# Re-interleaving of the RWKV first-pass schedule strings (ORDER1) and the engine that zeroes the block tiles

A Trainium2 kernel in Tile, reviewed for correctness before it was run.

## The reference

~~~python
import math
import jax
import jax.numpy as jnp
from jax import lax
import numpy as np
D_MODEL = 1024
BATCH = 1
SEQ = 512
DEPTH = 2
N_MIXERS = 4
EPS = 1e-6
MACARON_W = 0.5
D_FF = 2816
ROPE_BASE = 10000.0
REL_BUCKETS = 32
REL_MAX_DIST = 128
MLA_HEADS = 16
MLA_Q_RANK = 384
MLA_KV_RANK = 256
MLA_NOPE = 64
MLA_ROPE = 32
MLA_V = 64
MLA_Q_BLOCK = 128
RWKV_HEAD = 64
RWKV_HEADS = D_MODEL // RWKV_HEAD
RWKV_DECAY_LORA = 64
RWKV_A_LORA = 64
RWKV_GATE_LORA = 160
RWKV_GN_EPS = 64e-5
MOBA_HEADS = 16
MOBA_HEAD_DIM = D_MODEL // MOBA_HEADS
MOBA_BLOCK = 256
MOBA_TOPK = 3
MOBA_Q_CHUNK = 32
RET_HEADS = 4
RET_DK = D_MODEL // RET_HEADS
RET_DV = 2 * D_MODEL // RET_HEADS
RET_CHUNK = 128
RET_GN_EPS = 1e-5
kernel_name = 'hybrid_mla_rwkv7_moba_retnet_macaron_adaln'
def _rmsnorm(x, g):
    xf = x.astype(jnp.float32)
    y = xf * lax.rsqrt(jnp.mean(xf * xf, axis=-1, keepdims=True) + EPS)
    return (y * g.astype(jnp.float32)).astype(x.dtype)
def _modulate(x, g, shift, scale):
    return _rmsnorm(x, g) * (1 + scale[:, None, :]) + shift[:, None, :]
def _groupnorm_heads(y, w, b, eps):
    B, S, H, N = y.shape
    yf = y.astype(jnp.float32)
    mu = jnp.mean(yf, axis=-1, keepdims=True)
    var = jnp.mean(jnp.square(yf - mu), axis=-1, keepdims=True)
    yn = ((yf - mu) * lax.rsqrt(var + eps)).reshape(B, S, H * N)
    return yn * w.astype(jnp.float32) + b.astype(jnp.float32)
def _swiglu(h, w_in, w_out):
    gt, up = jnp.split(h @ w_in, 2, axis=-1)
    return (jax.nn.silu(gt) * up) @ w_out
def _rope_tables(seq, dim):
    inv = ROPE_BASE ** (-jnp.arange(0, dim, 2, dtype=jnp.float32) / dim)
    ang = jnp.arange(seq, dtype=jnp.float32)[:, None] * inv[None, :]
    return jnp.cos(ang), jnp.sin(ang)
def _apply_rope(x, cos, sin):
    half = x.shape[-1] // 2
    x1 = x[..., :half].astype(jnp.float32)
    x2 = x[..., half:].astype(jnp.float32)
    c = cos[None, :, None, :]
    s = sin[None, :, None, :]
    return jnp.concatenate([x1 * c - x2 * s, x1 * s + x2 * c], axis=-1).astype(x.dtype)
def _t5_bucket(dist):
    n = jnp.maximum(dist, 0)
    max_exact = REL_BUCKETS // 2
    nf = jnp.maximum(n, max_exact).astype(jnp.float32)
    large = max_exact + (jnp.log(nf / max_exact) / math.log(REL_MAX_DIST / max_exact)
                         * (REL_BUCKETS - max_exact)).astype(jnp.int32)
    large = jnp.minimum(large, REL_BUCKETS - 1)
    return jnp.where(n < max_exact, n, large)
def _dense_causal_attention(q, k, v):
    B, S, H, dq = q.shape
    dv = v.shape[-1]
    nq = S // MLA_Q_BLOCK
    qb = q.reshape(B, nq, MLA_Q_BLOCK, H, dq).transpose(1, 0, 3, 2, 4)
    kpos = jnp.arange(S)
    def one_block(args):
        qi, bi = args
        s = jnp.einsum('bhqd,bkhd->bhqk', qi, k).astype(jnp.float32)
        qpos = bi * MLA_Q_BLOCK + jnp.arange(MLA_Q_BLOCK)
        s = jnp.where(kpos[None, :] <= qpos[:, None], s, -jnp.inf)
        p = jax.nn.softmax(s, axis=-1).astype(v.dtype)
        return jnp.einsum('bhqk,bkhd->bqhd', p, v)
    o = lax.map(one_block, (qb, jnp.arange(nq)))
    return o.transpose(1, 0, 2, 3, 4).reshape(B, S, H * dv)
def _mla_mixer(h, w_in, q_norm, w_uq, kv_norm, w_ukv, w_out):
    B, S, _ = h.shape
    H = MLA_HEADS
    cq, ckv, k_rope = jnp.split(h @ w_in, [MLA_Q_RANK, MLA_Q_RANK + MLA_KV_RANK], axis=-1)
    q = (_rmsnorm(cq, q_norm) @ w_uq).reshape(B, S, H, MLA_NOPE + MLA_ROPE)
    kv = (_rmsnorm(ckv, kv_norm) @ w_ukv).reshape(B, S, H, MLA_NOPE + MLA_V)
    cos, sin = _rope_tables(S, MLA_ROPE)
    q = jnp.concatenate([q[..., :MLA_NOPE], _apply_rope(q[..., MLA_NOPE:], cos, sin)], axis=-1)
    k_rope = jnp.broadcast_to(_apply_rope(k_rope[:, :, None, :], cos, sin), (B, S, H, MLA_ROPE))
    k = jnp.concatenate([kv[..., :MLA_NOPE], k_rope], axis=-1)
    v = kv[..., MLA_NOPE:]
    o = _dense_causal_attention(q * (MLA_NOPE + MLA_ROPE) ** -0.5, k, v)
    return o @ w_out
def _rwkv7_mixer(h, mu, w_rkv, w0, wd1, wd2, a0, wa1, wa2, wg1, wg2, k_k, k_a, r_k, gn_w, gn_b, w_out):
    B, S, D = h.shape
    H, N = RWKV_HEADS, RWKV_HEAD
    xx = jnp.pad(h, ((0, 0), (1, 0), (0, 0)))[:, :-1] - h
    xs = h[:, :, None, :] + xx[:, :, None, :] * mu
    rkv = jnp.einsum('bsnd,nde->bsne', xs[:, :, :3], w_rkv)
    r, k, v = rkv[:, :, 0], rkv[:, :, 1], rkv[:, :, 2]
    xw, xa, xg = xs[:, :, 3], xs[:, :, 4], xs[:, :, 5]
    w = -jax.nn.softplus(-(w0 + jnp.tanh(xw @ wd1) @ wd2)) - 0.5
    decay = jnp.exp(-jnp.exp(w.astype(jnp.float32)))
    a = jax.nn.sigmoid((a0 + (xa @ wa1) @ wa2).astype(jnp.float32))
    g = jax.nn.sigmoid(xg @ wg1) @ wg2
    kk = (k * k_k).astype(jnp.float32).reshape(B, S, H, N)
    kk = kk / jnp.maximum(jnp.sqrt(jnp.sum(kk * kk, axis=-1, keepdims=True)), 1e-12)
    k_mod = k.astype(jnp.float32) * (1 + (a - 1) * k_a.astype(jnp.float32))
    def heads(t):
        return t.astype(jnp.float32).reshape(B, S, H, N)
    r_h, k_h, v_h, a_h, w_h = heads(r), heads(k_mod), heads(v), heads(a), heads(decay)
    def tm(t):
        return t.transpose(1, 0, 2, 3)
    def step(state, inp):
        r_t, w_t, k_t, v_t, ka_t, kb_t = inp
        sa = jnp.einsum('bhvk,bhk->bhv', state, ka_t)
        state = (state * w_t[:, :, None, :] + sa[..., None] * kb_t[:, :, None, :]
                 + v_t[..., None] * k_t[:, :, None, :])
        return state, jnp.einsum('bhvk,bhk->bhv', state, r_t)
    state0 = jnp.zeros((B, H, N, N), jnp.float32)
    _, y = lax.scan(step, state0, (tm(r_h), tm(w_h), tm(k_h), tm(v_h), tm(-kk), tm(kk * a_h)))
    y = y.transpose(1, 0, 2, 3)
    yn = _groupnorm_heads(y, gn_w, gn_b, RWKV_GN_EPS)
    bonus = (jnp.sum(r_h * k_h * r_k.astype(jnp.float32), axis=-1, keepdims=True) * v_h).reshape(B, S, D)
    return ((yn + bonus) * g.astype(jnp.float32)).astype(h.dtype) @ w_out
def _moba_mixer(h, w_in, rel_table, w_out):
    B, S, _ = h.shape
    H, dh, BLK, QC = MOBA_HEADS, MOBA_HEAD_DIM, MOBA_BLOCK, MOBA_Q_CHUNK
    qkv = (h @ w_in).reshape(B, S, 3, H, dh)
    q = qkv[:, :, 0].transpose(0, 2, 1, 3) * dh ** -0.5
    k = qkv[:, :, 1].transpose(0, 2, 1, 3)
    v = qkv[:, :, 2].transpose(0, 2, 1, 3)
    nb = -(-S // BLK)
    K = min(MOBA_TOPK, nb)
    pad = nb * BLK - S
    kb = jnp.pad(k, ((0, 0), (0, 0), (0, pad), (0, 0))).reshape(B, H, nb, BLK, dh)
    vb = jnp.pad(v, ((0, 0), (0, 0), (0, pad), (0, 0))).reshape(B, H, nb, BLK, dh)
    kmean = jnp.mean(kb.astype(jnp.float32), axis=3)
    table_t = rel_table.astype(jnp.float32).T
    nc = S // QC
    qc = q.reshape(B, H, nc, QC, dh).transpose(2, 0, 1, 3, 4)
    b_ix = jnp.arange(B)[:, None, None, None]
    h_ix = jnp.arange(H)[None, :, None, None]
    blk_ids = jnp.arange(nb)
    offs = jnp.arange(BLK)
    def chunk(args):
        qi, ci = args
        start = ci * QC
        qpos = start + jnp.arange(QC)
        own = start // BLK
        gate = jnp.einsum('bhqd,bhnd->bhqn', qi.astype(jnp.float32), kmean)
        gate = jnp.where(blk_ids < own, gate, -jnp.inf)
        top_s, top_i = lax.top_k(gate, K)
        valid = jnp.isfinite(top_s)
        k_sel = kb[b_ix, h_ix, top_i]
        v_sel = vb[b_ix, h_ix, top_i]
        pos_sel = top_i[..., None] * BLK + offs
        bias_sel = table_t[h_ix[..., None], _t5_bucket(qpos[:, None, None] - pos_sel)]
        s_sel = jnp.einsum('bhqd,bhqjkd->bhqjk', qi, k_sel).astype(jnp.float32) + bias_sel
        s_sel = jnp.where(valid[..., None], s_sel, -jnp.inf).reshape(B, H, QC, K * BLK)
        k_own = lax.dynamic_index_in_dim(kb, own, axis=2, keepdims=False)
        v_own = lax.dynamic_index_in_dim(vb, own, axis=2, keepdims=False)
        dist_own = qpos[:, None] - (own * BLK + offs)[None, :]
        s_own = jnp.einsum('bhqd,bhkd->bhqk', qi, k_own).astype(jnp.float32) + table_t[:, _t5_bucket(dist_own)]
        s_own = jnp.where(dist_own >= 0, s_own, -jnp.inf)
        p = jax.nn.softmax(jnp.concatenate([s_sel, s_own], axis=-1), axis=-1).astype(v.dtype)
        p_sel = p[..., :K * BLK].reshape(B, H, QC, K, BLK)
        p_own = p[..., K * BLK:]
        return (jnp.einsum('bhqjk,bhqjkd->bhqd', p_sel, v_sel)
                + jnp.einsum('bhqk,bhkd->bhqd', p_own, v_own))
    o = lax.map(chunk, (qc, jnp.arange(nc)))
    o = o.transpose(1, 0, 3, 2, 4).reshape(B, S, H * dh)
    return o @ w_out
def _retnet_mixer(h, w_in, gn_w, gn_b, w_out):
    B, S, D = h.shape
    H, DK, DV, C = RET_HEADS, RET_DK, RET_DV, RET_CHUNK
    q, k, v, g = jnp.split(h @ w_in, [D, 2 * D, 4 * D], axis=-1)
    cos, sin = _rope_tables(S, DK)
    q = _apply_rope(q.reshape(B, S, H, DK), cos, sin).astype(jnp.float32)
    k = _apply_rope(k.reshape(B, S, H, DK) * DK ** -0.5, cos, sin).astype(jnp.float32)
    v = v.reshape(B, S, H, DV).astype(jnp.float32)
    log_gamma = jnp.log1p(-jnp.exp2(-5.0 - jnp.arange(H, dtype=jnp.float32)))
    idx = jnp.arange(C, dtype=jnp.float32)
    diff = idx[:, None] - idx[None, :]
    dmask = jnp.where(diff >= 0, jnp.exp(jnp.maximum(diff, 0.0)[None] * log_gamma[:, None, None]), 0.0)
    zeta = jnp.exp((C - 1 - idx)[None, :] * log_gamma[:, None])
    xi = jnp.exp((idx + 1)[None, :] * log_gamma[:, None])
    gamma_c = jnp.exp(C * log_gamma)
    nc = S // C
    def chunks(t):
        return t.reshape(B, nc, C, H, t.shape[-1]).transpose(1, 0, 3, 2, 4)
    def step(R, inp):
        qc, kc, vc = inp
        inner = jnp.einsum('bhnd,bhmd->bhnm', qc, kc) * dmask
        o = (jnp.einsum('bhnm,bhme->bhne', inner, vc)
             + jnp.einsum('bhnd,bhde->bhne', qc, R) * xi[None, :, :, None])
        R = gamma_c[None, :, None, None] * R + jnp.einsum('bhmd,hm,bhme->bhde', kc, zeta, vc)
        return R, o
    R0 = jnp.zeros((B, H, DK, DV), jnp.float32)
    _, o = lax.scan(step, R0, (chunks(q), chunks(k), chunks(v)))
    o = o.transpose(1, 0, 3, 2, 4).reshape(B, S, H, DV)
    yn = _groupnorm_heads(o, gn_w, gn_b, RET_GN_EPS)
    return (jax.nn.silu(g.astype(jnp.float32)) * yn).astype(h.dtype) @ w_out
def setup_inputs(seed: int = 0) -> dict:
    key = jax.random.key(seed)
    ks = iter(jax.random.split(key, 48))
    f32 = jnp.float32
    def nrm(shape, scale):
        return scale * jax.random.normal(next(ks), shape, f32)
    def uni(shape, lo, hi):
        return jax.random.uniform(next(ks), shape, f32, lo, hi)
    D = D_MODEL
    n_mla, n_rwkv, n_moba, n_ret = [len(range(m, DEPTH, N_MIXERS)) for m in range(N_MIXERS)]
    gate_offset = jnp.zeros((3,), f32).at[2].set(1.0)
    return {
        'x': nrm((BATCH, SEQ, D), 1.0),
        'c': nrm((BATCH, D), 1.0),
        'ada_w': nrm((DEPTH, D, 9 * D), 0.2 * D ** -0.5),
        'ada_b': (nrm((DEPTH, 3, 3, D), 0.02) + gate_offset[None, None, :, None]).reshape(DEPTH, 9 * D),
        'norm_g': 1.0 + nrm((DEPTH, 3, D), 0.05),
        'ffn_w_in': nrm((DEPTH, 2, D, 2 * D_FF), D ** -0.5),
        'ffn_w_out': nrm((DEPTH, 2, D_FF, D), D_FF ** -0.5),
        'final_g': 1.0 + nrm((D,), 0.05),
        'rel_table': nrm((REL_BUCKETS, MOBA_HEADS), 0.5),
        'mla_w_in': nrm((n_mla, D, MLA_Q_RANK + MLA_KV_RANK + MLA_ROPE), D ** -0.5),
        'mla_q_norm': 1.0 + nrm((n_mla, MLA_Q_RANK), 0.05),
        'mla_w_uq': nrm((n_mla, MLA_Q_RANK, MLA_HEADS * (MLA_NOPE + MLA_ROPE)), MLA_Q_RANK ** -0.5),
        'mla_kv_norm': 1.0 + nrm((n_mla, MLA_KV_RANK), 0.05),
        'mla_w_ukv': nrm((n_mla, MLA_KV_RANK, MLA_HEADS * (MLA_NOPE + MLA_V)), MLA_KV_RANK ** -0.5),
        'mla_w_out': nrm((n_mla, MLA_HEADS * MLA_V, D), (MLA_HEADS * MLA_V) ** -0.5),
        'rwkv_mu': uni((n_rwkv, 6, D), 0.0, 1.0),
        'rwkv_w_rkv': nrm((n_rwkv, 3, D, D), D ** -0.5),
        'rwkv_w0': uni((n_rwkv, D), -6.5, -1.5),
        'rwkv_wd1': nrm((n_rwkv, D, RWKV_DECAY_LORA), D ** -0.5),
        'rwkv_wd2': nrm((n_rwkv, RWKV_DECAY_LORA, D), 0.5 * RWKV_DECAY_LORA ** -0.5),
        'rwkv_a0': nrm((n_rwkv, D), 0.1),
        'rwkv_wa1': nrm((n_rwkv, D, RWKV_A_LORA), D ** -0.5),
        'rwkv_wa2': nrm((n_rwkv, RWKV_A_LORA, D), RWKV_A_LORA ** -0.5),
        'rwkv_wg1': nrm((n_rwkv, D, RWKV_GATE_LORA), D ** -0.5),
        'rwkv_wg2': nrm((n_rwkv, RWKV_GATE_LORA, D), RWKV_GATE_LORA ** -0.5),
        'rwkv_k_k': 0.85 + nrm((n_rwkv, D), 0.05),
        'rwkv_k_a': 1.0 + nrm((n_rwkv, D), 0.05),
        'rwkv_r_k': nrm((n_rwkv, RWKV_HEADS, RWKV_HEAD), 0.1),
        'rwkv_gn_w': 1.0 + nrm((n_rwkv, D), 0.05),
        'rwkv_gn_b': nrm((n_rwkv, D), 0.02),
        'rwkv_w_out': nrm((n_rwkv, D, D), D ** -0.5),
        'moba_w_in': nrm((n_moba, D, 3 * D), D ** -0.5),
        'moba_w_out': nrm((n_moba, D, D), D ** -0.5),
        'ret_w_in': nrm((n_ret, D, 6 * D), D ** -0.5),
        'ret_gn_w': 1.0 + nrm((n_ret, 2 * D), 0.05),
        'ret_gn_b': nrm((n_ret, 2 * D), 0.02),
        'ret_w_out': nrm((n_ret, 2 * D, D), (2 * D) ** -0.5),
    }
def reference(x, c, ada_w, ada_b, norm_g, ffn_w_in, ffn_w_out, final_g, rel_table,
              mla_w_in, mla_q_norm, mla_w_uq, mla_kv_norm, mla_w_ukv, mla_w_out,
              rwkv_mu, rwkv_w_rkv, rwkv_w0, rwkv_wd1, rwkv_wd2, rwkv_a0, rwkv_wa1, rwkv_wa2,
              rwkv_wg1, rwkv_wg2, rwkv_k_k, rwkv_k_a, rwkv_r_k, rwkv_gn_w, rwkv_gn_b, rwkv_w_out,
              moba_w_in, moba_w_out, ret_w_in, ret_gn_w, ret_gn_b, ret_w_out):
    B = x.shape[0]
    c_act = jax.nn.silu(c)
    for i in range(DEPTH):
        mods = (c_act @ ada_w[i] + ada_b[i]).reshape(B, 3, 3, D_MODEL)
        h = _modulate(x, norm_g[i, 0], mods[:, 0, 0], mods[:, 0, 1])
        x = x + MACARON_W * mods[:, 0, 2][:, None, :] * _swiglu(h, ffn_w_in[i, 0], ffn_w_out[i, 0])
        h = _modulate(x, norm_g[i, 1], mods[:, 1, 0], mods[:, 1, 1])
        kind, j = i % N_MIXERS, i // N_MIXERS
        if kind == 0:
            y = _mla_mixer(h, mla_w_in[j], mla_q_norm[j], mla_w_uq[j], mla_kv_norm[j], mla_w_ukv[j], mla_w_out[j])
        elif kind == 1:
            y = _rwkv7_mixer(h, rwkv_mu[j], rwkv_w_rkv[j], rwkv_w0[j], rwkv_wd1[j], rwkv_wd2[j], rwkv_a0[j],
                             rwkv_wa1[j], rwkv_wa2[j], rwkv_wg1[j], rwkv_wg2[j], rwkv_k_k[j], rwkv_k_a[j],
                             rwkv_r_k[j], rwkv_gn_w[j], rwkv_gn_b[j], rwkv_w_out[j])
        elif kind == 2:
            y = _moba_mixer(h, moba_w_in[j], rel_table, moba_w_out[j])
        else:
            y = _retnet_mixer(h, ret_w_in[j], ret_gn_w[j], ret_gn_b[j], ret_w_out[j])
        x = x + mods[:, 1, 2][:, None, :] * y
        h = _modulate(x, norm_g[i, 2], mods[:, 2, 0], mods[:, 2, 1])
        x = x + MACARON_W * mods[:, 2, 2][:, None, :] * _swiglu(h, ffn_w_in[i, 1], ffn_w_out[i, 1])
    return _rmsnorm(x, final_g)
_drawn_inputs = setup_inputs
def setup_inputs(seed=0):
    import zlib
    import numpy as np
    out = dict(_drawn_inputs(seed))
    spreads = {}
    factors = {'mla_q_norm': 6.148,
     'mla_kv_norm': 3.437,
     'rwkv_wd1': 5.061,
     'rwkv_wd2': 4.999,
     'rwkv_a0': 3.709,
     'rwkv_gn_w': 8.082,
     'rwkv_gn_b': 20.651,
     'rwkv_k_k': 3.536}
    for name, (base, spread) in spreads.items():
        noise = np.random.default_rng([zlib.crc32(name.encode()), seed]).standard_normal(out[name].shape)
        drawn = base * np.exp(spread * noise) if base else spread * noise
        out[name] = jnp.asarray(drawn.astype(out[name].dtype))
    for name, factor in factors.items():
        out[name] = (out[name] * factor).astype(out[name].dtype)
    return out
~~~

## The kernel before

This version passed the check below.

Parts that the change does not touch are left out, as marked.

~~~python
import itertools
from contextlib import ExitStack
import numpy as np
import concourse.bass as bass
import concourse.tile as tile
from concourse import mybir
from concourse._compat import with_exitstack
F32 = mybir.dt.float32
F32R = mybir.dt.float32r
BF16 = mybir.dt.bfloat16
I32 = mybir.dt.int32
AF = mybir.ActivationFunctionType
ALU = mybir.AluOpType
AX = mybir.AxisListType
P = 128
S = 512
SH = S // 2
D = 1024
KT = D // P
NF = 22
NH = 11
NS = 4
GROUPS = (0, 3), (3, 7), (7, 8)
ORDER1 = {0: "kvfvfvkf", 1: "kvfgvfgvkggf", 6: "kvfgvfgkggfz", 7: "AfvggfvgBgfti", 8: "gvgvP0g1Tv0gv1010vCD01"}
ORDER2 = ("0", "1", "0e", "1e", "0e", "e1", "e0", "1e", "0", "1e", "0e", "1", "0e", "", "1", "")
NP = 8
KS = 4
THREE = (0, 0), (0, 1), (1, 0)
EPS = 1e-6
TAGS = {"t": 22, "u": 4, "s": 18, "k": 2, "A": 2, "B": 2, "C": 2, "D": 2}
MLA_ORDER = "sesreqkrvqsvsevqrevrqvvqwovv", "ssleveqvqrrsvqvservqveqrkkvov"
HALF = (slice(0, SH), slice(SH, S))
class _Norm:
    def __init__(self, kern, l, s, kind, tail, srcs=()):
        self.srcs, self.w = srcs, []
        self.k, self.kind, self.tail, self.acc, self.first = kern, kind, tail, None, None
        self.ready, self.sq, self.parts = 0, {}, {0: [], 1: []}
        if kind == "final":
            self.A, self.B = kern.final_g, None
        else:
            kern.mods_until(kern.AB, (l, s))
            self.A, self.B = kern.AB[l, s]
        self.h = None
    def pre(self, k):
        kern, nc = self.k, self.k.nc
        sq = kern.t("sq")
        nc.scalar.activation(sq, kern.x[k], AF.Square)
        if self.acc is None:
            self.acc = sq
        else:
            nc.gpsimd.tensor_tensor(self.acc, self.acc, sq, op=ALU.add)
    def square(self, k, hf):
        if hf == 0:
            self.sq[k] = self.k.t("sqh")
        sq = self.sq[k][:, HALF[hf]]
        self.k.nc.scalar.activation(sq, self.k.x[k][:, HALF[hf]], AF.Square)
        if k == self.tail[-1]:
            self.parts[hf].append(sq)
        else:
            acc = self.acc[:, HALF[hf]]
            self.k.nc.gpsimd.tensor_tensor(acc, acc, sq, op=ALU.add)
    def half(self, hf):
        for k in self.tail:
            self.square(k, hf)
        self.sums(hf)
        self.scale(hf)
    def sums(self, hf):
        self.r = self.k.rstd([self.acc[:, HALF[hf]]] + self.parts[hf], D, 2)
    def scale(self, hf):
        kern, nc = self.k, self.k.nc
        if self.h is None:
            self.h = [kern.hl("h", "t") if self.kind == "split" else kern.t("o", F32) for k in range(KT)]
        hs = HALF[hf]
        rb = kern.rows(self.r, 2)
        for k in range(KT):
            x = kern.x[k][:, hs]
            if self.kind == "final":
                o = self.h[k][:, hs]
                nc.vector.scalar_tensor_tensor(o, x, self.A[:, k:k + 1], rb, op0=ALU.mult, op1=ALU.mult)
                (nc.sync, nc.scalar)[k % 2 * hf].dma_start(kern.out[k, :, hs], o)
                continue
            t = kern.t("hn")[:, :SH]
            nc.vector.scalar_tensor_tensor(t, x, self.A[:, k:k + 1], rb, op0=ALU.mult, op1=ALU.mult)
            b = self.B[:, k:k + 1]
            hi, lo = self.h[k]
            nc.scalar.activation(hi[:, hs], t, AF.Identity, bias=b)
            nc.vector.scalar_tensor_tensor(lo[:, hs], t, b, hi[:, hs], op0=ALU.add, op1=ALU.subtract)
    def mixed(self, hf):
        kern, nc = self.k, self.k.nc
        if self.h is None:
            pairs = [kern.t2("h", F32, "t") for _ in range(KT // 2)]
            self.h = [pairs[k // 2][:, k % 2] for k in range(KT)]
            pairs = [kern.t2("xx", F32, "t") for _ in range(KT // 2)]
            self.xx = [pairs[k // 2][:, k % 2] for k in range(KT)]
            self.xs = [kern.hl("xs", "t" if k < 3 else "s") for k in range(KT)]
        hs = HALF[hf]
        b = max(hs.start, 1)
        ps = kern.rows(self.r, 2)
        rb = kern.t("rb")[:, :SH]
        nc.scalar.activation(rb, ps, AF.Copy)
        yield
        m = {}
        for i in range(KT + 4):
            if i < KT:
                h, xx, x = self.h[i], self.xx[i], kern.x[i][:, hs]
                t = kern.t("hn")[:, :SH]
                nc.vector.tensor_tensor(t, x, rb, op=ALU.mult)
                nc.scalar.activation(h[:, hs], t, AF.Identity, scale=self.A[:, i:i + 1], bias=self.B[:, i:i + 1])
                nc.gpsimd.tensor_tensor(xx[:, b:hs.stop], h[:, b - 1:hs.stop - 1], h[:, b:hs.stop], op=ALU.subtract)
                if hf == 0:
                    nc.gpsimd.tensor_scalar(xx[:, 0:1], h[:, 0:1], -1.0, None, op0=ALU.mult)
                yield
            if 3 <= i < KT + 3:
                k = i - 3
                if k % 2 == 0:
                    two = kern.t("xm")
                m[k] = two[:, HALF[k % 2]]
                nc.vector.scalar_tensor_tensor(m[k], self.xx[k][:, hs], kern.mu[:, 0, k:k + 1], self.h[k][:, hs],
                                               op0=ALU.mult, op1=ALU.add)
                nc.scalar.activation(self.xs[k][0][:, hs], m[k], AF.Copy)
                yield
            if i >= 4:
                hi, lo = self.xs[i - 4]
                nc.vector.tensor_tensor(lo[:, hs], m[i - 4], hi[:, hs], op=ALU.subtract)
                self.ready = i - 3
                yield
    def mix(self, n, k, t, pool=False):
        nc, mu = self.k.nc, self.k.mu[:, n, k:k + 1]
        if pool:
            nc.scalar.activation(t, self.xx[k], AF.Copy, scale=mu)
            nc.gpsimd.tensor_tensor(t, t, self.h[k], op=ALU.add)
        else:
            nc.vector.scalar_tensor_tensor(t, self.xx[k], mu, self.h[k], op0=ALU.mult, op1=ALU.add)
class _Engine:
    def __init__(self, tc, engine, after=None):
        self.tc, self.engine, self.after = tc, engine, after
    def __getattr__(self, name):
        op = getattr(self.engine, name)
        def call(*args, **kw):
            self.tc.keep_in_program_order(op(*args, **kw))
            if self.after:
                self.after()
        return call
class _InOrder:
    def __init__(self, tc, after):
        self.nc = tc.nc
        self.tensor, self.scalar, self.gpsimd = (_Engine(tc, getattr(tc.nc, e)) for e in ("tensor", "scalar", "gpsimd"))
        self.vector = _Engine(tc, tc.nc.vector, after)
    def __getattr__(self, name):
        return getattr(self.nc, name)
class _Weights:
    def __init__(self, kern, srcs):
        self.k, self.srcs, self.raw, self.ready = kern, list(srcs), [], []
        for _ in range(3):
            self.load()
    def load(self):
        if self.srcs:
            src, n = self.srcs.pop(0)
            self.raw.append((self.k.wraw(src.rearrange("p (k f) -> p k f", f=P), n), n))
    def split(self):
        if self.raw:
            self.ready.append(self.k.wsplit(*self.raw.pop(0)))
            self.load()
    def get(self):
        return self.ready.pop(0)
class _Kernel:
    def __init__(self, ctx, tc, a, out):
        self.tc, self.nc, self.a, self.out = tc, tc.nc, a, out
        self.const = ctx.enter_context(tc.tile_pool(name="const", bufs=1))
        self.gp = ctx.enter_context(tc.tile_pool(name="gp", bufs=1))
        self.wp = ctx.enter_context(tc.tile_pool(name="wp", bufs=1))
        self.sm = ctx.enter_context(tc.tile_pool(name="sm", bufs=4))
        self.dp = ctx.enter_context(tc.tile_pool(name="dp", bufs=1, space=bass.MemoryType.DRAM))
        self.pp = ctx.enter_context(tc.tile_pool(name="pp", bufs=1, space=bass.MemoryType.PSUM))
        self.n = 0
        self.filler = iter(())
    def t(self, name, dt=F32):
        self.n += 1
        return self.gp.tile([P, S], dt, name=f"{name}_{self.n}", tag="s", bufs=TAGS["s"])
    def t2(self, name, dt=F32, tag="t"):
        self.n += 1
        return self.gp.tile([P, 2, S], dt, name=f"{name}_{self.n}", tag=tag, bufs=TAGS[tag])
    def hl(self, name, tag="t"):
        if tag == "s":
            return self.t(name + "h", F32R), self.t(name + "l", F32R)
        t = self.t2(name, F32R, tag)
        return t[:, 0], t[:, 1]
    def ps(self, name, tag):
        self.n += 1
        return self.pp.tile([P, S], F32, name=f"{name}_{self.n}", tag=tag, bufs=TAGS[tag])
    def small(self, name, shape, dt=F32, bufs=4):
        self.n += 1
        return self.sm.tile(list(shape), dt, name=f"{name}_{self.n}", tag=name, bufs=bufs)
    def dram(self, name, shape):
        return self.dp.tile(list(shape), F32, name=name)
    def wraw(self, src, n):
        self.n += 1
        raw = self.wp.tile([P, 8, P], F32, name=f"wraw_{self.n}", tag="wraw", bufs=3)
        self.nc.sync.dma_start(raw[:, :n], src)
# ... lines 200 to 206 left out
    def whigh(self, raw, n):
        wh = self.wp.tile([P, 8, P], F32R, name=f"wh_{self.n}", tag="wh", bufs=3)
        wl = self.wp.tile([P, 8, P], F32R, name=f"wl_{self.n}", tag="wl", bufs=3)
# ... lines 210 to 289 left out
    def mod_steps(self, l, s, part):
        nc = self.nc
        j0, j1 = (0, 16) if part == 0 else (16, 24)
        m = self.const.tile([P, j1 - j0], F32, name=f"mod_{l}_{s}_{part}")
# ... lines 294 to 301 left out
        if part == 0:
            A = self.const.tile([P, KT], F32, name=f"A_{l}_{s}")
# ... lines 304 to 310 left out
    def pump(self, n=1):
        for _ in range(n):
            if next(self.mod_work, self) is self:
                break
    def mods_until(self, done, key):
        while key not in done:
            next(self.mod_work)
    def add_x(self, m, ps, g, sl=slice(0, S)):
        x = self.x[m][:, sl]
        self.nc.vector.scalar_tensor_tensor(x, ps[:, sl], g[:, m:m + 1], x, op0=ALU.mult, op1=ALU.add)
    def down(self, chunks, act, key, nxt=None, tail=(), pump=1, tags="ABC"):
        self.mods_until(self.gate, key)
        g = self.gate[key]
        total = sum(n for _, n in chunks(0))
        def tile_of(m, sl):
# ... lines 326 to 362 left out
    def tail_in_order(self, chunks, act, g, total, nxt, tail):
# ... lines 364 to 367 left out
        W = nxt.W = _Weights(self, chunks(m)[::-1] + [(w, KT) for w in rest])
# ... lines 369 to 451 left out
    def mla(self, norm, nxt):
        nc, a = self.nc, self.a
        H = 16
# ... lines 455 to 493 left out
        NB = 2
# ... lines 495 to 565 left out
        V = {}
# ... lines 567 to 586 left out
        def scores(hd):
# ... lines 588 to 614 left out
            def scales():
                for qt in reversed(range(4)):
                    rc, pt = self.small("rc", [P, 1], bufs=8), prob[hd][qt]
                    nc.vector.reciprocal(rc, sm[qt])
                    nc.gpsimd.tensor_tensor(pt, pt, rc.to_broadcast([P, (qt + 1) * P]), op=ALU.mult)
                    yield
            return products(), exps(), scales()
# ... lines 622 to 705 left out
    def rwkv(self, norm, nxt):
        nc, a = self.nc, self.a
        c = self.const
        vec = c.tile([P, 7, KT], F32, name="rw_vec")
        nc.sync.dma_start(vec, a["rwkv_vec"])
        k_k, k_a, r_k, gn_w, gn_b = (vec[:, i] for i in range(5))
        cm = c.tile([P, 6, P], F32, name="rw_cm")
# ... lines 713 to 715 left out
        hsel = c.tile([P, 2], F32, name="rw_hsel")
        nc.sync.dma_start(hsel, a["rwkv_hsel"])
        rest = c.tile([P, KT], F32, name="rw_rest")
# ... lines 719 to 788 left out
        def ones_ext():
            hi, lo = self.hl("l", "t")
            free.gpsimd.memset(hi[64:P].bitcast(F32), 1.0)
            free.gpsimd.memset(lo[64:P].bitcast(F32), 0.0)
            return hi, lo
        def low(n, x, do):
# ... lines 795 to 860 left out
            nc.scalar.activation(av[m], p, AF.Sigmoid)
        ard = self.dram("ard", (KT, P, 2 * S))
        rd = self.dram("rd", (KT, P, S))
        kd = self.dram("kd", (KT, P, S))
        rkd = self.dram("rkd", (KT, P, S))
        du = self.dram("du", (3, 64, 2, 32, 32))
        dl = self.dram("dl", (3, 64, 32, 32))
        dt = self.dram("dt", (3, 64, 2, 32, 32))
        dlo = self.dram("dlo", (3, 64, 32, 32))
        gc = {}
        def spread(src8, scale=1.0):
            ex = self.t("ex")
            nc.scalar.activation(ex.rearrange("p (h f) -> p h f", h=8), src8.unsqueeze(2).to_broadcast([P, 8, 64]),
                                 AF.Copy, scale=scale)
            return ex
        def units(t):
            return t.rearrange("p a (c f) -> p (a c) f", f=P)
        e8 = lambda t: t.rearrange("p (c f) -> p c f", c=8)
        def turned(src, dst):
            for i in range(4):
                q = slice(i * P, (i + 1) * P)
                tr(dst[:, q], src[:, q], self.ident)
        def head_sums(src, dst, mm=nc.tensor.matmul):
            for i in range(4):
                mm(dst[:, 2 * i:2 * i + 2], src[:, i * P:(i + 1) * P], hsel, start=True, stop=True)
        Bbs = [units(self.t2("Bb")) for _ in range(2)]
        for t in Bbs:
            nc.gpsimd.memset(t, 0.0)
        class Pair:
            pass
        pairs = {m: Pair() for m in range(KT)}
        def values():
            v = None
            for m in range(KT):
                ps = self.ps("pr", "A")
                w = W.get()
                W.split()
                products(ps, w, xs, range(4))
                yield
                if m:
                    values_turned(m - 1, v)
                products(ps, w, xs, range(4, 6))
                yield
                products(ps, w, xs, range(6, 8))
                v = self.t("v")
                nc.scalar.activation(v, ps, AF.Copy)
                nc.sync.dma_start(vd[m], v)
                yield
            values_turned(m, v)
            yield
        def values_turned(m, v):
            tm = self.t("tm").rearrange("p (i h f) -> p i h f", i=4, h=2)
            token_major(v, tm, "D")
            nc.sync.dma_start(vtd[m].rearrange("(i p) f -> p i f", p=P), tm.rearrange("p i h f -> p i (h f)"))
        def keys(m):
            f = pairs[m]
            f.kf = self.t("kf")
            nc.sync.dma_start(f.kf, kfd[m])
            yield
            f.kk, f.sq = self.t("kk"), self.t("sq")
            nc.scalar.activation(f.kk, f.kf, AF.Copy, scale=k_k[:, m:m + 1])
            nc.scalar.activation(f.sq, f.kk, AF.Square)
            yield
        def feat(m):
            f, col = pairs[m], slice(m, m + 1)
            ss = self.ps("ss", "B")
            head_sums(f.sq, ss, mm)
            cum = self.ps("cum", "B")
            for tt in range(4):
                mm(cum[:, tt * P:(tt + 1) * P], sig[m // 4][tt][:, (m % 4) * P:(m % 4 + 1) * P], tri,
                   start=True, stop=True)
            v8 = self.small("v8", [P, 8])
            nc.vector.tensor_scalar(v8, ss[:, 0:8], 1e-24, None, op0=ALU.max)
            f.G, f.Gi, f.km = self.t("G"), self.t("Gi"), self.t("km")
            nc.scalar.activation(f.G, cum, AF.Exp)
            nc.scalar.activation(f.Gi, cum, AF.Exp, scale=-1.0)
            nc.scalar.activation(f.km, av[m], AF.Identity, scale=k_a[:, col], bias=rest[:, col])
            ex = spread(self.rsqrt(v8, 8), -1.0)
            gc[m] = self.small("gc", [P, 8], bufs=8)
            nc.vector.tensor_copy(gc[m], e8(f.G)[:, :, 63])
            f.AR, ag = self.t2("AR"), self.t("ag")
            nc.gpsimd.tensor_tensor(ag, av[m], f.Gi, op=ALU.mult)
            nc.gpsimd.tensor_tensor(f.AR[:, 1], rv[m], f.G, op=ALU.mult)
            yield
            nc.vector.tensor_tensor(f.km, f.km, f.kf, op=ALU.mult)
            nc.gpsimd.tensor_tensor(f.kf, rv[m], f.km, op=ALU.mult)
            nc.sync.dma_start(rkd[m], f.kf)
            nc.gpsimd.tensor_tensor(f.km, f.km, f.Gi, op=ALU.mult)
            nc.sync.dma_start(kd[m], f.km)
            yield
            rn = self.ps("rn", "A")
            turned(ex, rn)
            nc.vector.tensor_tensor(f.kk, f.kk, rn, op=ALU.mult)
            nc.vector.scalar_tensor_tensor(f.sq, f.kk, -1.0, ag, op0=ALU.mult, op1=ALU.mult)
            f.Bb = Bbs[m % 2]
            for hh in range(2):
                r = slice(hh * 64, hh * 64 + 64)
                nc.scalar.activation(f.Bb[r, :, r], e8(f.sq)[r], AF.Copy)
            kk8, G8, A8 = e8(f.kk), e8(f.G), e8(f.AR[:, 0])
            nc.gpsimd.tensor_tensor(A8[:, :, 1:64], kk8[:, :, 1:64], G8[:, :, 0:63], op=ALU.mult)
            nc.gpsimd.tensor_copy(A8[:, :, 0:1], kk8[:, :, 0:1])
            nc.sync.dma_start(ard[m].rearrange("p (i f) -> p i f", i=2), f.AR)
            yield
        def gram(m):
            f = pairs[m]
            LT, MB = self.t("LT"), self.t("MB")
            LT8 = e8(LT)
            for hf in range(2):
                cs = slice(hf * 4, hf * 4 + 4)
                gp4 = self.ps("gram", "C").rearrange("p (c f) -> p c f", c=4)
                for c in range(4):
                    mm(gp4[:, c].rearrange("p (i f) -> p i f", i=2), f.Bb[:, hf * 4 + c],
                       f.AR[:, :, (hf * 4 + c) * 64:(hf * 4 + c + 1) * 64], start=True, stop=True)
                nc.vector.tensor_tensor(LT8[:, cs], gp4[:, :, 0:64], bc4(strict, 64), op=ALU.mult)
                nc.vector.tensor_tensor(e8(MB)[:, cs], gp4[:, :, 64:P], bc4(incl, 64), op=ALU.mult)
            g, pl, last = group(m)
            for hh in range(2):
                u = slice(pl * 16 + hh * 8, pl * 16 + hh * 8 + 8)
                for b in range(2):
                    r, q = (slice(i + b * 32, i + b * 32 + 32) for i in (hh * 64, 0))
                    nc.sync.dma_start(du[g, u, b].rearrange("c j t -> j c t"), LT8[r, :, q])
                nc.sync.dma_start(dl[g, u].rearrange("c j t -> j c t"), LT8[hh * 64:hh * 64 + 32, :, 32:64])
            if last:
                inverse[g] = solve(g)
                if g < 2:
                    next(inverse[g])
            nc.sync.dma_start(rd[m], MB)
            yield
            self.n += 1
            bak = self.gp.tile([P, 4, 2, 3, 64], F32, name=f"bak_{self.n}", tag="k", bufs=TAGS["k"])
            token_major(f.km, bak[:, :, :, 2], "D")
            yield
            token_major(f.AR[:, 0], bak[:, :, :, 1], "D")
            yield
            token_major(f.sq, bak[:, :, :, 0], "C")
            for hh in range(2):
                for c2 in range(2):
                    nc.sync.dma_start(bakd[m, hh, :, :, c2],
                                      bak[c2 * 64:c2 * 64 + 64, :, hh].rearrange("j i s f -> j i (s f)"))
            yield
        def group(m):
            g = next(g for g, (b, e) in enumerate(GROUPS) if b <= m < e)
            return g, m - GROUPS[g][0], m == GROUPS[g][1] - 1
        def solve(g):
            square = lambda n, tag="t": self.t2(n, F32, tag).rearrange("p a (i j) -> p (a i) j", j=32)
            units = 16 * (GROUPS[g][1] - GROUPS[g][0])
            n2 = 2 * units
            L, U, T = square("L")[0:units], square("U", "u")[0:n2], square("T", "u")[0:n2]
            nc.gpsimd.memset(T, 0.0)
            nc.gpsimd.memset(T.rearrange("p i j -> p (i j)")[:, 0:1024:33], 1.0)
            nc.sync.dma_start(L, dl[g, 0:units])
            nc.sync.dma_start(U, du[g, 0:units].rearrange("u b j t -> (u b) j t"))
            yield
            tt = (nc.gpsimd if g else nc.vector).tensor_tensor
            for j in range(31):
                n = 31 - j
                w = self.small("w", [P, 256], bufs=2)[0:n2, 0:n * (j + 1)].rearrange("p (i m) -> p i m", i=n)
                tt(w, U[:, j, j + 1:32].unsqueeze(2).to_broadcast([n2, n, j + 1]),
                                        T[:, j, 0:j + 1].unsqueeze(1).to_broadcast([n2, n, j + 1]), op=ALU.mult)
                yield
                t = T[:, j + 1:32, 0:j + 1]
                tt(t, t, w, op=ALU.add)
                if j == 12:
                    Lc = square("Lc")[0:units]
                    nc.scalar.activation(Lc, L.rearrange("p j i -> p i j"), AF.Copy)
                    nc.sync.dma_start(dlo[g, 0:units], Lc)
                if j < 30:
                    yield
            nc.sync.dma_start(dt[g, 0:units].rearrange("u b i j -> (u b) i j"), T)
            yield
        blocks = {}
        def block(name, p, n):
            key = name, p % n
            if key not in blocks:
                blocks[key] = units(self.t2(name))
                nc.gpsimd.memset(blocks[key], 0.0)
            return blocks[key]
        def load(p):
            f = Pair()
            f.Kb, f.VT, f.AT, f.Td, f.Lo = (block(n, p, 3 if n == "VT" else 2) for n in ("Kb", "VT", "AT", "Td", "Lo"))
            f.AR, f.R, f.MK = self.t2("AR"), self.t2("R"), units(self.t2("MK"))
            nc.sync.dma_start(f.AR, ard[p].rearrange("p (i f) -> p i f", i=2))
            for hh in range(2):
                r = slice(hh * 64, hh * 64 + 64)
                nc.sync.dma_start(f.Kb[r, :, r], e8(kd[p])[r])
            return f
        def load_rest(p, f):
            tok = lambda t: t[p].rearrange("(c j) f -> j c f", c=8)
            self.n += 1
            f.bak = self.gp.tile([P, 8, 3, 64], F32, name=f"bak_{self.n}", tag="k", bufs=TAGS["k"])
            nc.sync.dma_start(f.bak.rearrange("p c s f -> p (c s f)"), bakd[p].rearrange("h j i c f -> (h j) (i c f)"))
            nc.sync.dma_start(f.R[:, 0], rd[p])
            for hh in range(2):
                r = slice(hh * 64, hh * 64 + 64)
                nc.sync.dma_start(f.VT[r, :, r], tok(vtd)[:, :, r])
        def place(f):
            copy = lambda dst, src: nc.scalar.activation(dst, src, AF.Copy)
            copy(e8(f.R[:, 1]), f.bak[:, :, 0])
            yield
            copy(f.MK[:, :, 64:P], f.bak[:, :, 2])
            yield
            for hh in range(2):
                r = slice(hh * 64, hh * 64 + 64)
                copy(f.AT[r, :, r], f.bak[r, :, 1])
                yield
        def load_inverse(p, f):
            g, pl, _ = group(p)
            for hh in range(2):
                u = slice(pl * 16 + hh * 8, pl * 16 + hh * 8 + 8)
                for b in range(2):
                    r = slice(hh * 64 + b * 32, hh * 64 + b * 32 + 32)
                    nc.sync.dma_start(f.Td[r, :, r], dt[g, u, b].rearrange("c i j -> i c j"))
                nc.sync.dma_start(f.Lo[hh * 64 + 32:hh * 64 + 64, :, hh * 64:hh * 64 + 32],
                                  dlo[g, u].rearrange("c i j -> i c j"))
        def pre(f):
            AR, Kb, Td, Lo, AT, MK = f.AR, f.Kb, f.Td, f.Lo, f.AT, f.MK
            R = f.R.rearrange("p i (c f) -> p c i f", f=64)
            four = lambda t: t.rearrange("p (c f) -> p c f", c=4)
            def each(w, x, name, tag):
                ps = self.ps(name, tag)
                for c in range(4):
                    mm(ps[:, c * P:(c + 1) * P], w[:, c], x[:, c], start=True, stop=True)
                return ps
            def steps(hf):
                cs, tag = slice(hf * 4, hf * 4 + 4), "C"
                A1, A2, TM, LK, LKT = (self.t(n) for n in ("A1", "A2", "TM", "LK", "LKT"))
                gp4 = four(self.ps("gram2", tag))
                for c in range(4):
                    q = slice((hf * 4 + c) * 64, (hf * 4 + c + 1) * 64)
                    mm(gp4[:, c].rearrange("p (i f) -> p i f", i=2), Kb[:, hf * 4 + c], AR[:, :, q],
                       start=True, stop=True)
                yield
                nc.vector.tensor_tensor(LK.rearrange("p (c h f) -> p c h f", c=4, h=2),
                                        gp4[:, :, 0:64].unsqueeze(2).to_broadcast([P, 4, 2, 64]),
                                        mlak.rearrange("p (h f) -> p h f", h=2).unsqueeze(1)
                                        .to_broadcast([P, 4, 2, 64]), op=ALU.mult)
                nc.vector.tensor_tensor(MK[:, cs, 0:64], gp4[:, :, 64:P], bc4(incl, 64), op=ALU.mult)
                yield
                lt = self.ps("lkt", tag)
                for c in range(4):
                    tr(lt[:, c * P:(c + 1) * P], LK[:, c * P:(c + 1) * P], self.ident)
                yield
                nc.scalar.activation(LKT, lt, AF.Copy)
                yield
                a1 = self.ps("a1", tag)
                for c in range(4):
                    mm(four(a1)[:, c].rearrange("p (i f) -> p i f", i=2), Td[:, hf * 4 + c], R[:, hf * 4 + c],
                       start=True, stop=True)
                yield
                nc.scalar.activation(A1, a1, AF.Copy)
                yield
                a2 = each(Lo[:, cs], four(A1), "a2", tag)
                yield
                nc.scalar.activation(A2, a2, AF.Copy)
                yield
                a3 = each(Td[:, cs], four(A2), "a3", tag)
                yield
                nc.vector.tensor_tensor(TM, a3, A1, op=ALU.add)
                yield
                q1 = four(each(four(LKT), four(TM), "q1", tag))
                yield
                nc.vector.tensor_tensor(MK[:, cs], q1, MK[:, cs], op=ALU.add)
                yield
                q2 = four(each(AT[:, cs], four(TM), "q2", tag))
                yield
                nc.vector.tensor_tensor(R[:, cs, 0], q2[:, :, 0:64],
                                        AR[:, 1, HALF[hf]].rearrange("p (c f) -> p c f", c=4), op=ALU.add)
                nc.vector.tensor_tensor(R[:, cs, 1], q2[:, :, 64:P], bc4(eye, 64), op=ALU.add)
                yield
            return [steps(hf) for hf in range(2)]
        def chain(p, f):
            f.y = self.t("y")
            ST = None
            for hf in range(2):
                ys = self.ps("ys", "A")
                for ci in range(4):
                    c = hf * 4 + ci
                    q, qs = slice(ci * P, (ci + 1) * P), slice(ci * P + 64, ci * P + P)
                    mm(ys[:, q], f.VT[:, c], f.MK[:, c], start=True, stop=c == 0)
                    if c:
                        mm(ys[:, q].rearrange("p (i f) -> p i f", i=2), ST, f.R[:, :, c * 64:(c + 1) * 64],
                           start=False, stop=True)
                    if c < 7:
                        sb = self.small("sb", [P, P])
                        nc.vector.tensor_tensor(sb.rearrange("p (h f) -> p h f", h=2),
                                                ys[:, qs].unsqueeze(1).to_broadcast([P, 2, 64]),
                                                mbd.rearrange("p (h f) -> p h f", h=2), op=ALU.mult)
                    yield
                    if c < 7:
                        SN = turn[:, q]
                        tr(SN, sb, self.ident)
                        ST = self.small("st", [P, P])
                        nc.scalar.activation(ST, SN, AF.Copy, scale=gc[p][:, c:c + 1])
                    if ci == 3:
                        nc.scalar.activation(f.y[:, HALF[hf]].rearrange("p (c f) -> p c f", c=4),
                                             ys.rearrange("p (c f) -> p c f", c=4)[:, :, 0:64], AF.Copy)
                    yield
        def post(p, y):
            v, rk = self.t("v"), self.t("rk")
            nc.sync.dma_start(rk, rkd[p])
            nc.sync.dma_start(v, vd[p])
            raw = self.wraw(a["rwkv_g2"][p].rearrange("p (k f) -> p k f", f=P), 2)
            return post_steps(p, y, v, rk, raw)
        def post_steps(p, y, v, rk, raw):
            col = slice(p, p + 1)
            mr = self.small("sb", [P, P])
            nc.vector.tensor_scalar(mr, mbd, r_k[:, col], None, op0=ALU.mult)
            mean = self.ps("mean", "D")
            mm(mean, m64, y, start=True, stop=True)
            yield
            nc.vector.tensor_tensor(y, y, mean, op=ALU.subtract)
            sq = self.t("sq")
            nc.scalar.activation(sq, y, AF.Square)
            yield
            bb = self.ps("bb", "D")
            mm(bb, mr, rk, start=True, stop=True)
            yield
            nc.vector.tensor_tensor(v, v, bb, op=ALU.mult)
            wg = self.wsplit(raw, 2)
            yield
            vs = self.ps("vs", "D")
            head_sums(sq, vs, mm)
            yield
            v8 = self.small("v8", [P, 8])
            nc.vector.tensor_scalar(v8, vs[:, 0:8], 1.0 / 64, 64e-5, op0=ALU.mult, op1=ALU.add)
            root = self.rsqrt_steps(v8, 8)
            yield
            for _ in range(3):
                next(root)
                yield
                yield
            ex = spread(next(root))
            yield
            yield
            rb = self.ps("rb", "D")
            turned(ex, rb)
            yield
            nc.vector.scalar_tensor_tensor(y, y, gn_w[:, col], rb, op0=ALU.mult, op1=ALU.mult)
            nc.vector.tensor_tensor(v, y, v, op=ALU.add)
            yield
            g = self.ps("g", "D")
            for k in range(2):
                self.mm3(g, wg[0][:, k], wg[1][:, k], sg[k], k == 0, k == 1)
            yield
            nc.vector.scalar_tensor_tensor(v, v, gn_b[:, col], g, op0=ALU.add, op1=ALU.mult)
            o[p] = self.split(v, "o", "u" if p in (0, 1, 5, 6) else "t")
            yield
        pending = []
        def settle():
            for g in pending:
                next(g, None)
# ... lines 1212 to 1220 left out
        for i in range(KT + 1):
            work = {"v": vs, "k": keys(i + 1) if i + 1 < KT else none,
                    "f": feat(i) if i < KT else none, "g": gram(i - 1) if 0 < i <= KT else none}
            if i == 8:
                halves = work["0"], work["1"] = pre(tiles[0])
            for n, x in enumerate(ORDER1.get(i, ORDER1[1])):
                if n == 0 and i == 4:
                    self.filler = inverse[0]
# ... lines 1229 to 1290 left out
    def setup(self):
# ... lines 1292 to 1299 left out
        self.cact = c.tile([P, D], F32, name="cact")
        nc.sync.dma_start(self.cact, bass.AP(tensor=a["c"].tensor, offset=a["c"].offset, ap=[[0, P], [1, D]]))
        self.ident = c.tile([P, P], F32, name="ident")
        nc.gpsimd.dma_start(self.ident, a["ident"])
        self.ada_b = c.tile([P, 2, 72], F32, name="ada_b")
        nc.gpsimd.dma_start(self.ada_b, a["ada_b"])
        self.norm_g = c.tile([P, 2, 3, KT], F32, name="norm_g")
        nc.gpsimd.dma_start(self.norm_g, a["norm_g"])
        self.final_g = c.tile([P, KT], F32, name="final_g")
        nc.gpsimd.dma_start(self.final_g, a["final_g"])
        self.mu = c.tile([P, 6, KT], F32, name="rw_mu")
        nc.gpsimd.dma_start(self.mu, a["rwkv_mu"])
        self.ones = c.tile([P, 1], F32, name="ones")
        nc.vector.memset(self.ones, 1.0)
    def start(self):
        nc, a, c = self.nc, self.a, self.const
        norm = _Norm.__new__(_Norm)
        A, B, m = (c.tile([P, n], F32, name=name) for name, n in (("A_0_0", KT), ("B_0_0", KT), ("mod_0_0_0", 16)))
        one_b = c.tile([P, KT], F32, name="one_b")
        nc.gpsimd.tensor_scalar(one_b, self.ada_b[:, 0, 8:16], 1.0, None, op0=ALU.add)
        def mods(k, part):
            for j in part:
# ... lines 1322 to 1353 left out
        def ahead(k):
            mods(k, (8 + k, k))
            t[k] = self.t("hn")
            nc.gpsimd.tensor_scalar(t[k], self.x[k], A[:, k:k + 1], None, op0=ALU.mult)
            nc.gpsimd.tensor_tensor(t[k], t[k], rb, op=ALU.mult)
        for k in range(KT):
            b = B[:, k:k + 1]
# ... lines 1361 to 1399 left out
def _blocks(w):
    K, M = w.shape
# ... lines 1402 to 1466 left out
def kernel(**inputs):
# ... lines 1468 to 1472 left out
    for name, v in lay.items():
        arrays[f"in_{name}_dram"] = v
        args[name] = nc.dram_tensor(f"in_{name}_dram", v.shape, mybir.dt.from_np(v.dtype), kind="ExternalInput").ap()
    out = nc.dram_tensor("out_0_dram", (KT, P, S), F32, kind="ExternalOutput").ap()
# ... lines 1477 to 1481 left out
~~~

## The change

The change retunes the order in which the RWKV pair pipeline issues its value, key, feature, gram and pre-chain steps. Some value products move out of trips 4 and 5 into trip 8, where they can fill the TensorEngine while the first pair's dependent steps wait. The `z` step and the `B` step are brought forward. The zero fill of the block-diagonal tiles moves from GpSimd to VectorE, to take load off the GpSimd queue.

~~~diff
--- before.py
+++ after.py
@@ -20,9 +20,9 @@
 NF = 22
 NH = 11
 NS = 4
 GROUPS = (0, 3), (3, 7), (7, 8)
-ORDER1 = {0: "kvfvfvkf", 1: "kvfgvfgvkggf", 6: "kvfgvfgkggfz", 7: "AfvggfvgBgfti", 8: "gvgvP0g1Tv0gv1010vCD01"}
+ORDER1 = {0: "kvfvfvkf", 1: "kvfgvfgvkggf", 4: "kvfgvfgkggf", 5: "kvfgvfgkggf", 6: "zkvfgvfgkggf", 7: "AfvgBgfvgfti", 8: "gvgv0P1vg0v1vgT0v1v0101CD"}
 ORDER2 = ("0", "1", "0e", "1e", "0e", "e1", "e0", "1e", "0", "1e", "0e", "1", "0e", "", "1", "")
 NP = 8
 KS = 4
 THREE = (0, 0), (0, 1), (1, 0)
@@ -1032,9 +1032,9 @@
         def block(name, p, n):
             key = name, p % n
             if key not in blocks:
                 blocks[key] = units(self.t2(name))
-                nc.gpsimd.memset(blocks[key], 0.0)
+                nc.vector.memset(blocks[key], 0.0)
             return blocks[key]
         def load(p):
             f = Pair()
             f.Kb, f.VT, f.AT, f.Td, f.Lo = (block(n, p, 3 if n == "VT" else 2) for n in ("Kb", "VT", "AT", "Td", "Lo"))
~~~

## The check

The check is the build for the chip, then a run in the instruction-level simulator with its race detector on. The run must end, and the outputs must be finite and agree with the reference within bounds. The ways it can end:

A. it passes
B. a data race: two accesses to the same memory (SBUF, PSUM or DRAM) that nothing orders, a PSUM bank conflict among them
C. a semaphore race: a wait that different increments can meet, or an increment or clear that is not ordered with a wait and can change what the wait sees
D. deadlock or hang: instructions wait on each other for ever, whether the build finds the cycle, the simulator stops, or the run times out
E. NaN or inf turns up in an output or on the way
F. wrong values: finite, but they differ from the reference by more than the check allows
G. a read of memory that was never written or still holds another tile's data, or an access out of bounds
H. the build refuses the kernel: no space, an operand or instruction that the hardware rules do not allow, or a check of the builder such as low-precision accumulation
I. the chip stops the program with an error

## The review, before the run

The strings in `ORDER1` drive generators, so the first thing to check is that every generator still gets all its steps. Each trip rebuilds its dictionary with `"f": feat(i)` and `"g": gram(i - 1)`. A generator left unfinished at the end of a trip is dropped unless omitted code drains it.

**Values (`v`).** `values()` yields three times per pair plus once at the end, which is 25 segments.
- Old counts are 3 + 5·3 + 2 + 2 + 5 = 27.
- New counts are 3 + 3·3 + 2 + 2 + 2 + 2 + 7 = 27.
- This generator lives across trips. Segment 24, the last with products, now falls at the fourth `v` of trip 8. Segment 25 falls at the fifth, still before `CD`. Safe.

**Keys (`k`).** There are two segments and two letters in trips 0 to 6. Safe.

**Feat (`f`).** There are three segments. `"kvfgvfgkggf"`, `"zkvfgvfgkggf"` and `"AfvgBgfvgfti"` each hold three. Safe.

**Gram (`g`).** There are four segments:
1. the products, the `du`/`dl` and `rd` writes, and `inverse[g] = solve(g)`;
2. `token_major(f.km, bak[:, :, :, 2], "D")`;
3. `token_major(f.AR[:, 0], bak[:, :, :, 1], "D")`;
4. `token_major(f.sq, bak[:, :, :, 0], "C")` and all the `bakd[m, hh, :, :, c2]` DMAs.

Trips 4, 5 and 6 hold four `g`, and so does trip 8. The old trip 7, `"AfvggfvgBgfti"`, also held four. The new trip 7 reads A f v g B g f v g f t i, which is three.

Trip 7 runs `gram(6)`. Trip 8 replaces it with `gram(7)`, whose own four `g` are all needed. So segment 4 of pair 6 is never traced, and `bakd[6]` is never written.

Later, `load_rest(6, f)` runs `nc.sync.dma_start(f.bak..., bakd[p]...)` with p = 6. No write to that DRAM region exists to order against. Other pairs do write the same DRAM tile, so a whole-tile written check need not object.

The simulator poisons unwritten memory with NaN. `place` would then copy it to `f.R[:, 1]`, `f.MK[:, :, 64:P]` and `f.AT`. `a1`, `q2` and the state chain would carry it on towards the output, unless a check stops the run first. Only a drain in the omitted lines could save this, and every other visible trip has an exact `g` count.

**Block memset.** `blocks[key]` is zeroed once and cached. The DMAs in `load`, `load_rest` and `load_inverse`, and the ScalarE copies in `place`, all follow it in program order. Tile orders these accesses by tile access, so the engine change creates no race. The operand is SBUF fp32, which VectorE may write.

If `nc` here is the `_InOrder` wrapper, each memset also calls its `after` hook. Existing vector calls already do so. The memset sits in `block`, outside `solve`, so it adds no re-entry.

**Slots.** Moving `z` from the end to the start of trip 6 takes any `t` slots it claims slightly earlier. Earlier `av` tiles should be released as `feat` advances, but the full count of the 22 slots needs omitted code. An in-order VectorE waiting for a slot is a small deadlock risk.

**PSUM.** Both `gram2` tiles are evacuated before the fourth `g` of trip 8 asks for tag C. The two halves then alternate `lkt`, its copy, `a1` and the steps after it, within two slots. Tile orders bank reuse.

**Pre steps.** The letters go from five `0` and four `1` to five of each. `P` precedes the `a1` steps, and `t` and `i` still close trip 7, so pair 0's operands look placed. The `solve(0)` filler may advance at different points, and whether it is forced to finish before `i` is not visible.

**Numerics.** No arithmetic formula, dtype or layout changed.

The place that deserves the least trust is `7: "AfvgBgfvgfti"` against the four segments of `gram`. The cause would be a never-written read. A report phrased only as NaN is the main alternative.

Chances: A 0.20, B 0.02, C 0.01, D 0.07, E 0.25, F 0.04, G 0.38, H 0.02, I 0.01.

Forecast: G.

## The result

The version produced NaN or inf.

~~~text
NonfiniteError: bakd_11849 has 196608 nan elements, 100%
~~~

## The repair

A later version passed the same check. Against the failing version:

~~~diff
--- before.py
+++ after.py
@@ -15,19 +15,19 @@
 P = 128
 S = 512
 SH = S // 2
 D = 1024
 KT = D // P
 NF = 22
 NH = 11
 NS = 4
 GROUPS = (0, 3), (3, 7), (7, 8)
-ORDER1 = {0: "kvfvfvkf", 1: "kvfgvfgvkggf", 4: "kvfgvfgkggf", 5: "kvfgvfgkggf", 6: "zkvfgvfgkggf", 7: "AfvgBgfvgfti", 8: "gvgv0P1vg0v1vgT0v1v0101CD"}
+ORDER1 = {0: "kvfvfvkf", 1: "kvfgvfgvkggf", 4: "kvfgvfgkggf", 5: "kvfgvfgkggf", 6: "zkvfgvfgkggf", 7: "AfvgBgfvggfti", 8: "gvgv0P1vg0v1vgT0v1v0101CD"}
 ORDER2 = ("0", "1", "0e", "1e", "0e", "e1", "e0", "1e", "0", "1e", "0e", "1", "0e", "", "1", "")
 NP = 8
 KS = 4
 THREE = (0, 0), (0, 1), (1, 0)
 EPS = 1e-6
 TAGS = {"t": 22, "u": 4, "s": 18, "k": 2, "A": 2, "B": 2, "C": 2, "D": 2}
 MLA_ORDER = "sesreqkrvqsvsevqrevrqvvqwovv", "ssleveqvqrrsvqvservqveqrkkvov"
 HALF = (slice(0, SH), slice(SH, S))
 class _Norm:
~~~

## Why

`gram(m)` has four yields, so it needs four `next` calls, that is four `g` letters, to run to its last yield. Its segments are:

1. the gram products, the `du`, `dl` and `rd` writes, and `solve(g)` where the pair is the last of its group;
2. `token_major(f.km, bak[:, :, :, 2], "D")`;
3. `token_major(f.AR[:, 0], bak[:, :, :, 1], "D")`;
4. `token_major(f.sq, bak[:, :, :, 0], "C")` and the four DMAs into `bakd[m, hh, :, :, c2]`.

Each trip of the schedule loop builds new entries: `"g": gram(i - 1) if 0 < i <= KT else none`. Trip 7 therefore drives `gram(6)`, and trip 8 replaces it with `gram(7)`.

The old string for trip 7, `"AfvggfvgBgfti"`, has four `g`. The changed one, `"AfvgBgfvgfti"`, has three. `gram(6)` stops at its third yield. Trip 8 also holds exactly four `g`, and all of them go to `gram(7)`. Segment 4 of pair 6 is never traced, so no instruction that stores `bakd[6]` exists in the program. No engine order is wrong. The store is simply absent.

`load_rest` later reads the whole slice of a pair: `nc.sync.dma_start(f.bak.rearrange("p c s f -> p (c s f)"), bakd[p].rearrange("h j i c f -> (h j) (i c f)"))`. For p = 6 it reads bytes that nothing wrote, and the simulator holds NaN there.

The size in the message fits. One pair's slice has 2 (`h`) × 64 (`j`) × 4 (`i`) × 2 (`c`) × 192 (`s f`) = 196608 elements, and the destination tile has 128 × 8 × 3 × 64 = 196608. The tool reports "bakd_11849 has 196608 nan elements, 100%". All of the slice is NaN because all four stores stand in segment 4. Columns 1 and 2 of `bak` were filled in SBUF by segments 2 and 3, but they never left it.

The message names `bakd`, so the fault showed at or near this read rather than in the final output.

The repair changes one letter: trip 7 becomes `"AfvgBgfvggfti"`, with four `g`. Segment 4 of pair 6 is issued again, and the stores reach `bakd[6]` before the later read. That cures the fault: the missing data is produced, and nothing is masked or pre-filled.

The other strings of `ORDER1` and `nc.vector.memset(blocks[key], 0.0)` are the same in the failing and the passing version, so they did not cause this failure.

Two things are not settled. The message does not name the pair; 6 follows from counting letters. The lines that issue `load_rest` for it are left out, so the trip of the failing read is not shown.

## On a chip

By the code, a chip would be harmed too: the DMA in `load_rest` would bring in whatever DRAM held at `bakd[6]`, and `place` would copy it into `f.R`, `f.MK` and `f.AT`, so pair 6 would be computed from bytes that this run never produced. What those bytes would hold on a chip is shown nowhere.

## The review in hindsight

The review found the cause. Its letter count for trip 7 ("The new trip 7 reads A f v g B g f v g f t i, which is three") and its list of four `gram` segments lead straight to the unwritten `bakd[6]`.

It then chose G, with E second. The step that went wrong is "The cause would be a never-written read", used to pick the letter. The same review had already said "Other pairs do write the same DRAM tile, so a whole-tile written check need not object" and "The simulator poisons unwritten memory with NaN". Both sentences point to a report of NaN. Once memory is filled with NaN, a DMA that reads a never-written slice of a float32 DRAM tile other pairs have written is more likely to surface as a non-finite value than as a refused access. Its own argument should have put E above G.

The 0.20 left on a pass rested on a possible drain in lines that are left out, which could not be ruled out beforehand.

## What to carry to other kernels

When a string or table decides how often generators are advanced, count each generator's yields and compare them with its letters, trip by trip, after every reordering. A generator rebuilt each trip silently loses whatever follows its last advance unless something drains it, and a store in a segment that is never reached vanishes without any ordering error. In this simulator such a missing store to part of a DRAM buffer was reported as NaN, and the element count in the message showed how large a slice was missing.
